# A change to a kernel

A Trainium2 kernel in raw Bass. Each change is traced through the code before it is run; then its result is given, and at the end why.

## The inputs

From the reference program:

~~~python
D_MODEL = 1024
BATCH = 1
SEQ = 256
DEPTH = 2
GRID_W = 64
ROPE_THETA = 500000.0
Q_BLOCK = 128
A_HEADS = 4
A_HEAD_DIM = 64
A_ROT = A_HEAD_DIM // 4
A_Q = A_HEADS * 2 * A_HEAD_DIM
A_K = A_HEADS * 2 * A_HEAD_DIM
A_V = A_HEADS * 2 * A_HEAD_DIM
B_HEADS = 8
B_NOPE = 64
B_ROPE = 32
B_V = 64
B_Q_RANK = 256
B_KV_RANK = 128
C_HEADS = 16
C_HEAD_DIM = 64
C_WIDTH = C_HEADS * C_HEAD_DIM
NA_ROWS = 8
NA_COLS = 16
N_GROUPS = 4
EXPERTS_PER_GROUP = 8
N_EXPERTS = N_GROUPS * EXPERTS_PER_GROUP
TOP_K = 2
D_EXPERT = 512
MOE_BLOCK = 128
DN_ALPHA = (2 * DEPTH) ** 0.25
DN_BETA = (8 * DEPTH) ** -0.25
LN_EPS = 1e-5
RMS_EPS = 1e-6
EVEN_IN = A_Q + A_K + A_V + B_Q_RANK + B_KV_RANK + B_ROPE
EVEN_SPLITS = (A_Q, A_Q + A_K, A_Q + A_K + A_V, A_Q + A_K + A_V + B_Q_RANK,
               A_Q + A_K + A_V + B_Q_RANK + B_KV_RANK)
EVEN_OUT = A_HEADS * 2 * A_HEAD_DIM + B_HEADS * B_V
N_EVEN = (DEPTH + 1) // 2
N_ODD = DEPTH // 2
DEPTH_2 = 1
D_MIX = D_MODEL
D_LRU = D_MIX // 2
def setup_inputs(seed=0):
    out = dict(first_inputs(seed))
    for name, value in second_inputs(seed + 1).items():
        if name != "x":
            out[name + "_2"] = value
    return out
def setup_inputs(seed=0):
    import zlib
    import numpy as np
    out = dict(_drawn_inputs(seed))
    spreads = {}
    factors = {'even_lam_k2': 3.211,
     'even_subln_g': 5.215,
     'even_q_norm_g': 8.0,
     'even_kv_norm_g': 8.0,
     'odd_rel_bias': 23.407,
     'b_router_group': 4.393,
     'b_router_expert': 6.351,
     'lru_gate_a_b_2': 31.081,
     'lru_gate_x_b_2': 8.0,
     'ret_norm_gain_2': 3.044,
     'ffn_conv_b_2': 4.514,
     'lru_norm_gain_2': 2.892,
     'norm2_gain_2': 3.235}
    for name, (base, spread) in spreads.items():
        noise = np.random.default_rng([zlib.crc32(name.encode()), seed]).standard_normal(out[name].shape)
        drawn = base * np.exp(spread * noise) if base else spread * noise
        out[name] = __import__('jax').numpy.asarray(drawn.astype(out[name].dtype))
    for name, factor in factors.items():
        out[name] = (out[name] * factor).astype(out[name].dtype)
    return out
~~~

## The kernel

This version passes the check below. Parts that the changes do not touch are left out, as marked.

~~~python
import math
from contextlib import ExitStack
import numpy as np
import concourse.bass as bass
from concourse import mybir
F32 = mybir.dt.float32
F32R = mybir.dt.float32r
I32 = mybir.dt.int32
ALU = mybir.AluOpType
ACT = mybir.ActivationFunctionType
AX = mybir.AxisListType.X
P = 128
SEQ, D = 256, 1024
T = SEQ // P
C = D // P
DEPTH = 2
# ... lines 17 to 36 left out
ROUTE = GROUPS + EXPERTS
LRU, LRU_T, LRU_CONV = 512, 4, 4
# ... lines 39 to 41 left out
TILES = 4
# ... lines 43 to 82 left out
Q_N1, Q_CW, Q_CB, Q_BA, Q_BX, Q_LAM, Q_LN, Q_N2 = 0, 8, 24, 28, 32, 36, 40, 44
# ... lines 84 to 86 left out
Q_W = Q_KVN + 1
def bass_two_blocks(nc, x, w_in, w_uq, w_ukv, w_o, w_qkv, na_bias, w_o2, ln_rows, rows, cols, w_route,
                    w_gate, w_up, w_down, w_in2, gates, w_out2, ffn_up, ffn_down, table, table2, out):
    with ExitStack() as ctx:
        def sb(name, shape, dt=F32):
            return ctx.enter_context(nc.sbuf_tensor(name, shape, dt))
        def sem(name):
            return ctx.enter_context(nc.semaphore(name))
# ... lines 95 to 110 left out
        COLS = sb("COLS", [P, Q_W])
        WR = sb("WR", [P, DEPTH, C, ROUTE])
# ... lines 113 to 167 left out
        XL, GL, LX, LA = (cut(1024 * i, LRU_T, SEQ) for i in range(4))
        KT2 = cut(4352, L_W)
        rot_c = KT2[:, L_ROT:L_DEC].rearrange("p (s t f) -> p s t f", s=2, t=T)
        GATE = cut(6144, 2, LRU_T * P)
        LI, LT_ = cut(7168, LRU_T, SEQ), cut(8192, LRU_T, SEQ)
# ... lines 173 to 194 left out
        m1, m2, i1, i2, p2, g1, g2 = (stat(T) for _ in range(7))
# ... lines 196 to 198 left out
        spl = [stat(LRU_T) for _ in range(5)]
        spl_series = stat(LRU_T)
        slot_gate = stat(1)
        LOG = sb("LOG", [P, T, ROUTE])
        ONE1, ONE2, ELOG = sb("ONE1", [P, T, EXPERTS]), sb("ONE2", [P, T, EXPERTS]), sb("ELOG", [P, T, EXPERTS])
        RANK, WGT = sb("RANK", [P, T, EXPERTS + 2]), sb("WGT", [P, T, EXPERTS + 2])
# ... lines 205 to 211 stand in the diff
        tr_done, tr_act, tr_dve = sem("tr_done"), sem("tr_act"), sem("tr_dve")
        pj_done, pj_free = sem("pj_done"), [sem("pj_free0"), sem("pj_free1")]
        var_ready, std_ready = sem("var_ready"), sem("std_ready")
        rope_ready, rank_ready, mla_ready, lam_ready, lam_exp = (sem(n) for n in (
            "rope_ready", "rank_normed", "mla_ready", "lam_ready", "lam_exp"))
        d_score, d_nb, d_exp, d_w, d_pt, d_ptc, d_pv, d_o = (sem(n) for n in (
            "d_score_done", "d_nb_ready", "d_exp_done", "d_w_ready", "d_pT_done", "d_pT_copied", "d_pv_done",
            "d_o_copied"))
        d_sq, ao_scale, ao_ready, pool_step, a_rec, a_p0 = (sem(n) for n in (
            "d_squares_done", "ao_scale_ready", "ao_ready", "pool_step", "reciprocal_ready", "prob0_ready"))
        a_score, a_free, a_nb, a_exp, a_p, a_pt, a_ptc, a_pv, a_o = (sem(n) for n in (
            "score_done", "score_free", "nb_ready", "exp_done", "prob_ready", "pT_done", "pT_copied", "pv_done",
            "o_copied"))
        logits_done, r_gmax, r_gexp, r_d, r_p2, r_one, rank_done, r_top, top_done, flag_ready, route_ready = (
            sem(n) for n in ("logits_done", "group_max", "group_exp", "top_gap", "second_exp", "chosen_ready",
                             "rank_done", "rank_top", "top_done", "flag_ready", "route_ready"))
        def signals(tag):
            return {n: sem(f"{tag}_{n}") for n in (
# ... lines 230 to 234 left out
        over_loaded = [sem(f"over{l}_loaded") for l in range(DEPTH)]
        over_free = [sem(f"over{l}_slots_free") for l in range(DEPTH)]
        over_shift = [sem(f"over{l}_shifted") for l in range(DEPTH)]
        acc_done = sem("acc_done")
        xp_ready = sem("x_by_row_ready")
        lru_cvd, lru_gm, lru_g, lru_t, lru_a, lru_sq, lru_sqr, lru_y = (sem(n) for n in (
            "lru_conv", "lru_gate_mm", "lru_gates", "lru_tanh", "lru_decay",
            "lru_squares", "lru_sum", "lru_out"))
        sp_exp, sp_in = sem("softplus_exp"), sem("softplus_in")
        r_rope, r_sc, r_scd, r_o, r_oc, r_y, r_silu, r_gain = (sem(n) for n in (
            "ret_rope", "ret_score", "ret_decayed", "ret_out", "ret_out_copied", "ret_y", "ret_silu", "ret_gate_gain"))
        x_hi, x_lo, w_hi, w_lo, w_used, a_hi, a_lo = (sem(n) for n in (
            "x_high_ready", "x_low_ready", "w_high_ready", "w_low_ready", "w_used", "act_high_ready", "act_low_ready"))
        f_cv0, f_cv, f_act, f_gelu = (sem(n) for n in (
            "ffn_conv0", "ffn_conv", "ffn_act", "ffn_gelu"))
        out_ready, stored = sem("out_ready"), sem("stored")
# ... lines 251 to 256 left out
        def item(src, a, b, used, value):
            items.append((src, slot(len(items), a, b), used, value))
# ... lines 259 to 263 left out
        def split_buffers(name, holes):
            at = [holes[b // 2] % RING * SLOT + b % 2 * 2048 for b in range(TILES)]
            return [tuple(part(f"{name}_{half}{b}", "ring", at[b] + n * 1024, [P, C // TILES, 512])
                          for n, half in enumerate(("high", "low"))) for b in range(TILES)]
        G_EIN, G_UQ, G_UKV, G_EO, G_QKV, G_OO, G_IN2, G_OUT2 = 0, 4, 6, 8, 10, 16, 18, 24
# ... lines 269 to 292 left out
        def split_items(w, order, k0, g_end):
            first, its = len(items), []
            for g, n in enumerate(order):
                if g % (RING - 2) == 0:
                    for _ in range(2):
                        hole(pj_done, 2 * g_end)
                its.append(item(columns(w, n), C, 512, w_lo, k0 + TILES * (g + 1)))
            return (first, first + 1), its
        holes, I_QKV = split_items(w_qkv, QKV, 0, G_OO)
        S_QKV = dict(g0=G_QKV, items=I_QKV, bufs=split_buffers("qkv", holes), k0=0, u0=0, x0=0, free=(acc_done, 1))
        I_OO = out_items(w_o2, G_OO)
        I_MOE.append(expert_items(1))
        K_IN2, U_IN2 = 6 * TILES, 6 * (TILES - 1)
        holes, I_IN2 = split_items(w_in2, IN2, K_IN2, G_OUT2)
        S_IN2 = dict(g0=G_IN2, items=I_IN2, bufs=split_buffers("in2", holes), k0=K_IN2, u0=U_IN2, x0=T,
# ... lines 308 to 310 left out
        I_UP = [item(columns(ffn_up, n), C, 512, w_lo, K_FFN + 4 * n + 4) for n in range(FF2 // 512)]
        I_DN = [item(ffn_down[512 * n:512 * (n + 1), :].rearrange("(c p) f -> p c f", p=P), 4, D, w_lo, K_FFN + FF2_T + 4 * n + 4)
# ... lines 313 to 326 left out
        def split_tile(s, k):
            i = s["items"][k // TILES]
            rows_ = C // TILES
            return i, slot(i, C, 512)[:, k % TILES * rows_:(k % TILES + 1) * rows_, :], s["bufs"][k % TILES]
        def split_used(s, k):
            if k % TILES == TILES - 1:
                return pj_done, 2 * (s["g0"] + k // TILES) + 2
            return w_used, s["u0"] + k // TILES * (TILES - 1) + k % TILES + 1
        TR = {}
# ... lines 336 to 343 left out
            def link(ins):
                n[0] += 1
                ins.then_inc(steps, 1)
                eng.wait_ge(steps, n[0])
            return link
        def rope(e, link, x4, rot, half, heads, tmp):
            for t in range(T):
# ... lines 351 to 358 left out
                e.tensor_tensor(x1, a, b, ALU.subtract)
# ... lines 360 to 365 left out
        def _(sp):
            sp.dma_start(X[:, :, :], x.rearrange("(t p) d -> p t d", p=P)).then_inc(x_loaded, 16)
            sp.dma_start(KT[:, :], table).then_inc(x_loaded, 16)
            def load(i):
                src, view, _, _ = items[i]
                if i >= RING:
                    sp.wait_ge(items[i - RING][2], items[i - RING][3])
                sp.dma_start(view, src).then_inc(slot_loaded[i % RING], 16)
            def load_expert(l, k, e, loaded=None):
                slot_no = ring_item(l, k) % RING
                signal = slot_loaded[slot_no] if loaded is None else loaded
                sp.dma_start(ring[:, slot_no, :], expert_source(l, e, k)).then_inc(signal, 16)
            def load_experts(l, arena_free):
                for n in range(6 * AHEAD):
                    k, e, place = n % 6, n // 6 * 2 + n % 2, n % POOL
                    if n == POOL:
                        sp.wait_ge(flag_ready, l + 1)
                        more = sp.value_load(FLAG[0:1, l:l + 1], min_val=0, max_val=1)
                    if n >= POOL:
                        sp.wait_ge(*expert_used(l, n - POOL))
                    elif place < RING:
                        i = ring_item(l, place)
                        sp.wait_ge(items[i - RING][2], items[i - RING][3])
                    elif place < POOL - 1:
                        sp.wait_ge(pj_done, arena_free)
                    else:
                        sp.wait_ge(logits_done, l + 1)
                    if place < RING:
                        slot_no = ring_item(l, place) % RING
                        sp.dma_start(ring[:, slot_no, :], expert_source(l, e, k))\
                            .then_inc(slot_loaded[slot_no], 16)
                    else:
                        sp.dma_start(FIRST[place - RING], expert_source(l, e, k))\
                            .then_inc(early_loaded[place - RING], 16)
                for k in range(6):
                    sp.wait_ge(*expert_used(l, 6 * AHEAD - POOL + k))
                    load_expert(l, k, AHEAD * 2 + k % 2)
                with sp.Fori(AHEAD + 1, PAIRS) as p:
                    for k in range(6):
                        used = (moe["gate_done"], moe["up_done"], moe["y_done"])[k // 2]
                        sp.wait_ge(used, (p + PAIRS * l) * (2 if k >= 4 else 1))
                        load_expert(l, k, p * 2 + k % 2)
                with sp.If(more > 0):
                    with sp.Fori(0, ROUNDS_MORE) as r:
                        with sp.Fori(0, PAIRS) as p:
                            sp.wait_ge(over_free[l], r * PAIRS + p + 1)
                            for k in range(6):
                                load_expert(l, k, p * 2 + k % 2, over_loaded[l])
                    sp.wait_ge(over_free[l], ROUNDS_MORE * PAIRS + 1)
            for i in I_EIN:
                load(i)
# ... lines 417 to 423 stand in the diff
            for i in I_QKV + I_OO:
                load(i)
                if i == I_QKV[0]:
                    sp.dma_start(G[:, :, :], na_bias).then_inc(bias_loaded, 16)
            load_experts(1, 2 * G_OO + 1)
            for i in I_IN2 + I_OUT2 + I_UP + I_DN:
                load(i)
                if i == I_IN2[1]:
                    sp.dma_start(KT2[:, :], table2).then_inc(table2_loaded, 16)
                    sp.dma_start(GATE[:, :, :], gates).then_inc(table2_loaded, 16)
            for t in range(T):
                sp.wait_ge(out_ready, t + 1)
                sp.dma_start(out[t * P:(t + 1) * P, :], X[:, t, :]).then_inc(stored, 16)
            sp.wait_ge(stored, 16 * T)
        @block.gpsimd
        def _(pool):
            def norm_rows(n):
                pool.dma_start(LNR[:, :, :].rearrange("p a d -> p (a d)"),
                               ln_rows[n, :].partition_broadcast(P)).then_inc(ln_loaded, 16)
            def low_tiles(s, ks):
                for k in ks:
                    _, src, (high, low) = split_tile(s, k)
                    pool.wait_ge(w_hi, s["k0"] + k + 1)
                    nc.gpsimd.tensor_tensor(low[:, :, :], src, high[:, :, :], ALU.subtract).then_inc(w_lo, 1)
# ... lines 448 to 458 left out
            for t in range(T):
                pool.wait_ge(pj_free[t], G_EO)
# ... lines 461 to 466 left out
            for t in range(T):
                nc.gpsimd.tensor_copy(kc4[:, t, :, 0:B_NOPE], kv4[:, t, :, 0:B_NOPE])
                last = nc.gpsimd.tensor_copy(kc4[:, t, :, B_NOPE:B_QK],
# ... lines 470 to 476 stand in the diff
                last = nc.gpsimd.tensor_tensor(ao[t], ao[t], rs_a[:, t, :].unsqueeze(2).broadcast_to([P, A_HEADS, P]),
                                               ALU.mult)
            link(last)
# ... lines 480 to 484 left out
            low_tiles(S_QKV, range(3 * TILES))
            pool.wait_ge(x_ready, 4)
            norm_rows(2)
            low_tiles(S_QKV, range(3 * TILES, 6 * TILES))
# ... lines 489 to 491 left out
                                        ALU.mult).then_inc(a_p0, 1)
            rows_of_x(1)
            next_norm_rows(1, 3)
# ... lines 495 to 501 stand in the diff
                last = nc.gpsimd.tensor_tensor(TOK[:, t, 1536:2048], TOK[:, t, 1536:2048], LNR[:, 0, 0:RET_HEADS * RET_DIM],
                                               ALU.mult)
            last.then_inc(r_gain, 1)
# ... lines 505 to 507 left out
        def _(pe):
            def transposes(name, source, width=P, blocks=None):
                k0, groups = TR[name]
                blocks = 2 * groups if blocks is None else blocks
                for g in range(groups):
                    k = k0 + g
# ... lines 514 to 521 left out
            def transposes_by_token(name, source, ready=None, n0=0, tiles=range(T)):
                k0 = TR[name][0]
                for t in tiles:
                    if ready is not None:
                        pe.wait_ge(ready, n0 + t + 1)
                    for h in range(2):
                        k = k0 + 2 * t + h
# ... lines 529 to 539 left out
            def normed_and_first_chunk(name, source, ready, n0, s):
                for t in range(T):
                    transposes_by_token(name, source, ready, n0, [t])
                    split_project(s, 0, [t])
            def project(g, i, lhsT, rhs, kt, tiles=range(T)):
                pe.wait_ge(*arrived(i))
                for t in tiles:
                    if g >= 2:
                        pe.wait_ge(pj_free[t], g - 1)
# ... lines 549 to 555 left out
            def recurrence_tile(c, t):
                return LX[:, c, t * P:(t + 1) * P]
            def project_out(g0, i, rows=range(C), tile=mixed_tile):
                for t in range(T):
                    for n in range(2):
                        if t == 0:
                            pe.wait_ge(*arrived(i[n]))
                        pe.wait_ge(pj_free[t], g0 + n - 1)
# ... lines 564 to 568 left out
            def project_t(g, i):
                pe.wait_ge(*arrived(i))
                for half in range(2):
                    if g >= 2:
                        pe.wait_ge(pj_free[half], g - 1)
# ... lines 574 to 580 left out
            def split_products(s, j, tiles, target, operands):
                g = s["g0"] + j
                for q in range(TILES):
                    if tiles[0] == 0:
                        pe.wait_ge(w_lo, s["k0"] + TILES * j + q + 1)
                    for t in tiles:
                        if q == 0:
                            pe.wait_ge(pj_free[t], g - 1)
# ... lines 589 to 595 left out
                        if q == TILES - 1:
                            last.then_inc(pj_done, 1)
                    if q < TILES - 1 and tiles[-1] == T - 1:
                        last.then_inc(w_used, 1)
            def split_project(s, j, tiles=range(T)):
                if j == 0:
                    pe.wait_ge(x_lo, s["x0"] + tiles[-1] + 1)
                def operands(t, _, c, bufs):
                    tok = slice(t * P, (t + 1) * P)
                    high, low = (b[:, c % 2, :] for b in bufs)
                    return (XHI[:, c, tok], high), (XHI[:, c, tok], low), (XLO[:, c, tok], high)
                split_products(s, j, tiles, lambda t: [lambda b: b[:, :]], operands)
            def split_project_t(s, j):
                halves = [lambda b: b[:, 0:SEQ], lambda b: b[:, SEQ:2 * SEQ]]
                def operands(half, part_, c, bufs):
                    f = 2 * half + halves.index(part_)
                    high, low = (b[:, c % 2, f * P:(f + 1) * P] for b in bufs)
                    return (high, XHI[:, c, :]), (high, XLO[:, c, :]), (low, XHI[:, c, :])
# ... lines 614 to 673 left out
            def experts(s, n, g, matrix, x_rows, first=False, last_of=None):
# ... lines 675 to 708 left out
                                                    w[e][:, j, 512 * half:512 * half + 512],
                                                    start=(j == 0), stop=(j == FE // P - 1))
                    last.then_inc(s["y_done"], 1)
# ... lines 712 to 717 stand in the diff
                                                start=(c == 0), stop=(c == C - 1))
                last.then_inc(logits_done, 1)
                for b in range(4):
# ... lines 721 to 798 left out
            for t in range(T):
                pe.wait_ge(pj_free[t], G_EO)
# ... lines 801 to 844 left out
            split_project(S_QKV, 5)
            for t in range(2):
                pe.wait_ge(pj_free[t], G_OO)
# ... lines 848 to 854 left out
            transposes_by_token("ln2", X, x_ready, 4)
            transposed("ln2")
            moe_layer(1)
# ... lines 858 to 864 stand in the diff
                for half in range(2):
                    for f in range(2):
                        c = 2 * half + f
# ... lines 868 to 875 stand in the diff
            pe.wait_ge(pj_free[0], G_IN2 + 5)
            pe.wait_ge(lru_sq, 1)
            for c in range(LRU_T):
                last = nc.tensor.matmul(bank[0][:, 0:SEQ], ones, LT_[:, c, :], start=(c == 0), stop=(c == LRU_T - 1))
            last.then_inc(lru_sqr, 1)
            transposed("rqk")
            for h in range(RET_HEADS):
# ... lines 883 to 889 stand in the diff
                pe.wait_ge(r_scd, h + 1)
                if h >= 2:
                    pe.wait_ge(r_oc, h - 1)
# ... lines 893 to 898 left out
            project_out(G_OUT2, I_OUT2, range(LRU_T), recurrence_tile)
# ... lines 900 to 902 left out
            project_out(G_OUT2, I_OUT2, range(LRU_T, C))
            transposes_by_token("n2", XN, xn_ready, 2)
            pe.wait_ge(x_lo, X_FFN + T)
            for f in range(FF2_T):
                pe.wait_ge(w_lo, K_FFN + f + 1)
# ... lines 908 to 924 left out
            for c in range(DOWN_T - WBUF):
                pe.wait_ge(w_lo, K_FFN + FF2_T + c + 1)
# ... lines 927 to 930 left out
            for t in range(T):
                for c in range(DOWN_T - WBUF, DOWN_T):
                    if t == 0:
                        pe.wait_ge(w_lo, K_FFN + FF2_T + c + 1)
# ... lines 935 to 938 left out
        def _(act):
            def evac_transposes(name, dest, width=P, blocks=None, gain=None):
                k0, groups = TR[name]
                blocks = 2 * groups if blocks is None else blocks
                for g in range(groups):
                    k = k0 + g
# ... lines 945 to 956 left out
            def evac_token(name, t, gain=None):
                k = TR[name][0] + 2 * t
                act.wait_ge(tr_done, k + 1)
                src = bank[4 + k % 4][:, :].rearrange("p (c s) -> p c s", s=P)
                if gain is None:
                    last = nc.scalar.copy(XT[:, 0:4, t * P:(t + 1) * P], src)
                else:
                    for c in range(4):
                        last = nc.scalar.activation(XT[:, c, t * P:(t + 1) * P], src[:, c, :], ACT.Copy,
                                                    scale=COLS[:, gain + c:gain + c + 1])
# ... lines 967 to 970 left out
            def evac_chunk(g, dest):
                act.wait_ge(pj_done, 2 * g + 1)
                nc.scalar.copy(dest, bank[g % 2 * 2][:, 0:dest.free_size()].rearrange("p (a b) -> p a b", b=dest.shape[2])
                               if len(dest.shape) == 3 else bank[g % 2 * 2][:, 0:dest.shape[1]]).then_inc(pj_free[0], 1)
            roots = [0]
            def root(v):
                roots[0] += 1
                act.wait_ge(var_ready, roots[0])
                nc.scalar.activation(v, v, ACT.Sqrt).then_inc(std_ready, 1)
# ... lines 980 to 982 left out
            def attention(a0, n, probs, probs_t, scale):
                for i in range(n + 3):
# ... lines 985 to 991 left out
                    if i < n:
# ... lines 993 to 996 left out
                        for t in range(T):
                            src = bank[4 + a % 3][:, t * SEQ:(t + 1) * SEQ] if scale is not None else probs[a % 4][:, t, :]
                            last = nc.scalar.activation(probs[a % 4][:, t, :], src, ACT.Exp, bias=nb[:, a % 4, t:t + 1],
# ... lines 1000 to 1018 left out
            def moe_layer(l):
                act.wait_ge(r_gmax, l + 1)
                for t in range(T):
                    last = nc.scalar.activation(rg[:, t, 0:GROUPS], LOG[:, t, 0:GROUPS], ACT.Exp, bias=gmn[:, t:t + 1],
# ... lines 1023 to 1025 left out
                nc.scalar.activation(p2, p2, ACT.Exp).then_inc(r_p2, 1)
# ... lines 1027 to 1036 left out
            def high_tiles(s, ks):
                for k in ks:
                    i, src, (high, _) = split_tile(s, k)
                    act.wait_ge(*arrived(i))
                    act.wait_ge(*(s["free"] if k < TILES else split_used(s, k - TILES)))
                    nc.scalar.copy(high[:, :, :], src).then_inc(w_hi, 1)
# ... lines 1043 to 1046 left out
            def next_tiles(s, j, evac):
                more = j + 1 < len(s["items"])
                if more:
                    high_tiles(s, range(TILES * (j + 1), TILES * (j + 2) - 1))
                evac()
                if more:
# ... lines 1053 to 1062 stand in the diff
            evac_transposes("c", lambda b, n: CT[:, b, :], blocks=3, gain=lambda b: COLS[:, Q_QN + b:Q_QN + b + 1])
            def d_exps(h):
                for m in range(2):
# ... lines 1066 to 1068 left out
                    for t in range(T):
                        last = nc.scalar.activation(PB[2 * (h % 2) + m][:, t, :],
                                                    bank[4 + 2 * (h % 2) + m][:, t * SEQ:(t + 1) * SEQ], ACT.Exp,
# ... lines 1072 to 1105 left out
            high_tiles(S_QKV, range(2))
            for t in range(T):
                root(var_l[:, t:t + 1])
                if t == 0:
                    high_tiles(S_QKV, range(2, TILES))
                evac_token("ln1", t)
                high_input("ln1", t)
            for n in range(6):
                dest = (OQ if n < 3 else OK)[:, 4 * ((n - 1) % 2):4 * ((n - 1) % 2) + 2, :] if 0 < n < 5 else \
                    OV[:, 0, 512 * (n // 5):512 * (n // 5) + 512]
                next_tiles(S_QKV, n, lambda: evac_chunk(G_QKV + n, dest))
# ... lines 1117 to 1120 left out
            high_tiles(S_IN2, range(2))
            for t in range(T):
                root(var_l[:, t:t + 1])
                root(var_l[:, t:t + 1])
                if t == 0:
                    high_tiles(S_IN2, range(2, TILES))
                evac_token("n1", t, Q_N1)
                high_input("n1", t)
            def evac_2(n):
                evac_chunk(G_IN2 + n, TOK[:, 0, 512 * (IN2[n] - 2):512 * (IN2[n] - 1)])
            next_tiles(S_IN2, 0, lambda: evac_2(0))
            next_tiles(S_IN2, 1, lambda: evac_chunk(G_IN2 + 1, XL[:, 0:2, :]))
            g = G_IN2 + 2
            high_tiles(S_IN2, range(3 * TILES, 4 * TILES - 1))
            act.wait_ge(pj_done, 2 * g + 1)
            nc.scalar.activation(GL[:, 0:2, :], bank[g % 2 * 2][:, :].rearrange("p (a b) -> p a b", b=SEQ),
                                 ACT.Gelu_apprx_tanh).then_inc(pj_free[0], 1)
            act.wait_ge(pj_done, 2 * g + 2)
            act.wait_ge(pj_free[1], g)
            nc.scalar.activation(GL[:, 2:4, :], bank[g % 2 * 2 + 1][:, :].rearrange("p (a b) -> p a b", b=SEQ),
                                 ACT.Gelu_apprx_tanh).then_inc(pj_free[1], 1)
            high_tiles(S_IN2, [4 * TILES - 1])
            for t in range(T):
# ... lines 1144 to 1163 stand in the diff
            root(LI[:, 0, :])
            root(var_h[:, :, :])
            evac_transposes("yr", lambda b, n: MT[:, 4 + b:4 + b + n, :])
            def high_weights(k):
                i, src = ffn_weights(k)
# ... lines 1169 to 1171 left out
                nc.scalar.copy(WHI[k % WBUF][:, :, :], src).then_inc(w_hi, 1)
# ... lines 1173 to 1183 left out
            for f in range(FF2_T + 2):
                if f < FF2_T:
# ... lines 1186 to 1188 left out
                    nc.scalar.activation(CV[f % 4], bank[f % 4][:, 0:SEQ], ACT.Identity,
                                         scale=COLS[:, Q_FW + 2 * FF2_T + f:Q_FW + 2 * FF2_T + f + 1],
                                         bias=COLS[:, Q_FB + f:Q_FB + f + 1]).then_inc(f_cv0, 1)
# ... lines 1192 to 1202 left out
        def _(dve):
            v = nc.vector
            link = counted(dve, dve_step)
            def evac_transposes(name, dest, width=P, blocks=None, gain=None):
                k0, groups = TR[name]
                blocks = 2 * groups if blocks is None else blocks
                for g in range(groups):
                    k = k0 + g
# ... lines 1211 to 1222 left out
            def evac_token(name, t, gain=None):
# ... lines 1224 to 1226 left out
                src = bank[4 + k % 4][:, :].rearrange("p (c s) -> p c s", s=P)
                if gain is None:
                    last = v.tensor_copy(dst, src)
                else:
                    last = v.tensor_tensor(dst, src, COLS[:, gain + 4:gain + 8].unsqueeze(2).broadcast_to([P, 4, P]),
# ... lines 1232 to 1236 left out
            def evac_chunk(g, dest):
                dve.wait_ge(pj_done, 2 * g + 2)
                src = bank[g % 2 * 2 + 1]
                v.tensor_copy(dest, src[:, 0:dest.free_size()].rearrange("p (a b) -> p a b", b=dest.shape[2])
                              if len(dest.shape) == 3 else src[:, 0:dest.shape[1]]).then_inc(pj_free[1], 1)
            def add_out(g0, t, alpha):
                for n in range(2):
                    dve.wait_ge(pj_done, 2 * g0 + 2 * t + n + 1)
                    xs = X[:, t, 512 * n:512 * n + 512]
                    v.scalar_tensor_tensor(xs, xs, alpha, bank[(g0 + n) % 2 * 2 + t][:, :], ALU.mult, ALU.add)\
                        .then_inc(pj_free[t], 1)
                dve.wait_ge(pj_free[t], g0 + 2)
# ... lines 1249 to 1253 left out
            roots = [0]
            def inverse_root(var, out_):
                dve.wait_ge(std_ready, roots[0])
                link(v.reciprocal(out_, var))
            def ask_root(ins):
                roots[0] += 1
                ins.then_inc(var_ready, 1)
            norms = [0]
            def layer_norm(add, then=None, evac=None, low=None):
                for t in range(T):
# ... lines 1264 to 1269 left out
                    if t and low is not None:
                        low(t - 1)
                    link(v.bn_aggr(mv[:, t, :], bst[:, t, :, :].rearrange("p a b -> p (a b)")))
                    ask_root(v.tensor_scalar(var_l[:, t:t + 1], mv[:, t, 1:2], LN_EPS, None, ALU.add))
                    dve.wait_ge(ln_loaded, 16 * (norms[0] + 1))
                    link(v.scalar_tensor_tensor(X[:, t, :], X[:, t, :], mv[:, t, 0:1], LNR[:, 0, :], ALU.subtract, ALU.mult))
# ... lines 1276 to 1285 left out
                if low is not None:
                    low(T - 1)
# ... lines 1288 to 1295 left out
            def low_input(t, x0):
                tok = slice(t * P, (t + 1) * P)
                dve.wait_ge(x_hi, x0 + t + 1)
                v.tensor_tensor(XLO[:, :, tok], XT[:, :, tok], XHI[:, :, tok], ALU.subtract).then_inc(x_lo, 1)
# ... lines 1300 to 1304 left out
            def attention(a0, n, probs, dest, scale, bias):
                for i in range(n + 5):
# ... lines 1307 to 1323 left out
                    if 0 <= i - 1 < n:
                        a = a0 + i - 1
                        dve.wait_ge(a_exp, a + 1)
                        if bias is not None:
                            v.reciprocal(sm[:, a % 4, :], sm[:, a % 4, :]).then_inc(a_rec, 1)
# ... lines 1329 to 1333 left out
                        link(v.reciprocal(sm[:, a % 4, :], sm[:, a % 4, :]))
# ... lines 1335 to 1349 left out
            def experts(s, pair, n, g):
# ... lines 1351 to 1372 left out
                for half in range(2):
                    cols_ = slice(512 * half, 512 * half + 512)
                    dve.wait_ge(s["y_high"], n * 2 + half + 1)
                    v.scalar_tensor_tensor(YLO[:, cols_], bank[6 + half][:, :], slot_gate, YHI[:, cols_].bitcast(F32),
                                           ALU.mult, ALU.subtract).then_inc(s["y_copied"], 1)
            def moe_layer(l, then, evac, low):
# ... lines 1379 to 1403 left out
                v.tensor_tensor(p2, m2, m1, ALU.subtract).then_inc(r_d, 1)
# ... lines 1405 to 1407 left out
                link(v.reciprocal(gw, gsum))
                dve.wait_ge(r_p2, l + 1)
                link(v.tensor_scalar(g2, p2, 1.0, None, ALU.add))
                link(v.reciprocal(g1, g2))
# ... lines 1412 to 1433 left out
                with dve.If(more > 0):
                    s = over[l]
                    dve.wait_ge(moe["gather_hi"], (PAIRS + 1) * (l + 1))
                    with dve.Fori(0, ROUNDS_MORE) as r:
# ... lines 1438 to 1440 left out
                        select(s, 0, 0)
                        first_tokens(s, r * (PAIRS + 1))
                        with dve.Fori(0, PAIRS) as p:
# ... lines 1444 to 1454 stand in the diff
            link(v.tensor_tensor(sq, E[:, :, CQ0:KR0], E[:, :, CQ0:KR0], ALU.mult))
            v.tensor_reduce(var_b[:, :, 0], sq[:, :, 0:Q_RANK], AX, ALU.add)
            link(v.tensor_reduce(var_b[:, :, 1], sq[:, :, Q_RANK:Q_RANK + KV_RANK], AX, ALU.add))
# ... lines 1458 to 1460 left out
                .then_inc(rope_ready, 1)
            inverse_root(var_b[:, :, :], rs_b[:, :, :])
            for t in range(T):
# ... lines 1464 to 1470 stand in the diff
            link(v.tensor_tensor(lt, lam[:, :, 0, :], lam[:, :, 1, :], ALU.mult))
            v.tensor_reduce(lamv, lt, AX, ALU.add).then_inc(lam_ready, 1)
            evac_chunk(G_EIN + 3, E[:, 1, 1024:1536])
            dve.wait_ge(lam_exp, 1)
            link(v.scalar_tensor_tensor(nlam, lamv[:, 1:2], -LAMBDA_INIT, lamv[:, 0:1], ALU.add, ALU.subtract))
            dve.wait_ge(pj_free[0], 4)
            evac_transposes("qk", lambda b, n: QKT[:, b:b + n, :])
            evac_transposes("c", lambda b, n: CT[:, b, :], blocks=3, gain=lambda b: COLS[:, Q_QN + b:Q_QN + b + 1])
# ... lines 1479 to 1485 left out
            def d_weights(h):
                dve.wait_ge(d_exp, 2 * h + 2)
                s4 = dsm[:, h % 2, :, :]
                link(v.reciprocal(s4, s4))
# ... lines 1490 to 1531 left out
            layer_norm(lambda t: add_out(G_OO, t, ALPHA))
            evac_by_token("ln2")
            moe_layer(1, lambda t: normed(t, XN), lambda t: evac_token("n1", t, Q_N1),
# ... lines 1535 to 1546 stand in the diff
            dve.wait_ge(pj_free[1], G_IN2 + 2)
            def tap(j, c):
                return COLS[:, Q_CW + j * LRU_T + c:Q_CW + j * LRU_T + c + 1]
            for c in range(LRU_T):
                last = v.tensor_scalar(LX[:, c, :], XL[:, c, :], tap(3, c), COLS[:, Q_CB + c:Q_CB + c + 1], ALU.mult, ALU.add)
            link(last)
            for j in range(1, LRU_CONV):
                for c in range(LRU_T):
                    last = v.scalar_tensor_tensor(LX[:, c, j:SEQ], XL[:, c, 0:SEQ - j], tap(3 - j, c), LX[:, c, j:SEQ],
                                                  ALU.mult, ALU.add)
                    if j == LRU_CONV - 1:
# ... lines 1558 to 1600 stand in the diff
            for h in range(RET_HEADS):
                dve.wait_ge(r_sc, h + 1)
                v.tensor_tensor(RS[:, h, :], bank[4 + h][:, 0:DEC_W], KT2[:, L_DEC + h * DEC_W:L_DEC + (h + 1) * DEC_W],
                                ALU.mult).then_inc(r_scd, 1)
            inverse_root(LI[:, 0, :], LI[:, 1, :])
            for c in range(LRU_T):
# ... lines 1607 to 1613 stand in the diff
                    .then_inc(r_oc, 1)
            dve.wait_ge(r_oc, RET_HEADS)
            for t in range(T):
# ... lines 1617 to 1625 left out
            for t in range(T):
                for h in range(RET_HEADS):
                    last = v.tensor_scalar(YR[:, t, h * P:(h + 1) * P], YR[:, t, h * P:(h + 1) * P], hmv[:, t, h, 0:1],
                                           rs_h[:, t, h:h + 1], ALU.subtract, ALU.mult)
# ... lines 1630 to 1635 left out
            def low_weights(k):
                dve.wait_ge(w_hi, K_FFN + k + 1)
                v.tensor_tensor(WLO[k % WBUF][:, :, :], ffn_weights(k)[1], WHI[k % WBUF][:, :, :], ALU.subtract)\
                    .then_inc(w_lo, 1)
            def low_products(c):
                dve.wait_ge(a_hi, c + 1)
                v.tensor_tensor(ALO[c % WBUF][:, :], ACTT[:, c, :], AHI[c % WBUF][:, :], ALU.subtract).then_inc(a_lo, 1)
# ... lines 1643 to 1650 left out
            for f in range(FF2_T):
                dve.wait_ge(f_cv0, f + 1)
                for j in (1, 2):
                    wj = COLS[:, Q_FW + (2 - j) * FF2_T + f:Q_FW + (2 - j) * FF2_T + f + 1]
# ... lines 1655 to 1671 left out
            dve.wait_ge(ln_loaded, 16 * 6)
# ... lines 1673 to 1681 left out
def lay_out(i):
# ... lines 1683 to 1709 left out
    gates = np.zeros((P, 2, LRU_T, P), np.float32)
# ... lines 1711 to 1714 left out
    return {
        "x": i["x"][0], "w_in": i["even_w_in"][0], "w_uq": i["even_w_uq"][0], "w_ukv": i["even_w_ukv"][0],
        "w_o": i["even_w_o"][0], "w_qkv": i["odd_w_qkv"][0], "na_bias": bias, "w_o2": i["odd_w_o"][0],
        "ln_rows": ln_rows, "rows": rows, "cols": cols, "w_route": route, "w_gate": i["w_gate"], "w_up": i["w_up"],
        "w_down": i["w_down"], "w_in2": i["w_in_2"][0], "gates": gates.reshape(P, 2, LRU_T * P),
# ... lines 1720 to 1736 left out
~~~

## The check

Each version is built for the chip and then run in the instruction-level simulator with its race detector on. The run must end, and the outputs must be finite and agree with the reference within bounds. A version can fail by a data race, a semaphore race, a deadlock, NaN or inf, wrong values, a read of memory that it has not written, or a refusal by the build. The simulator fills memory that was never written with NaN and refuses most reads of bytes that still belong to an earlier tile.

## Change 1, to the kernel above

~~~diff
--- before.py
+++ after.py
@@ -205,7 +205,7 @@
         x_loaded, const_loaded, table2_loaded, bias_loaded = (sem(n) for n in (
             "x_loaded", "const_loaded", "table2_loaded", "bias_loaded"))
         early_loaded = [sem(f"early_loaded{i}") for i in range(EARLY)]
-        ln_loaded = sem("ln_loaded")
+        ln_loaded, route_loaded = sem("ln_loaded"), sem("route_loaded")
         slot_loaded = [sem(f"slot_loaded{i}") for i in range(RING)]
         x_ready, xn_ready = sem("x_ready"), sem("xn_ready")
         dve_step = sem("dve_step")
@@ -417,7 +417,7 @@
                 if i == 0:
                     sp.dma_start(COLS[:, :], cols).then_inc(const_loaded, 16)
                     sp.dma_start(ROWS[:, :], rows[0, :].partition_broadcast(P)).then_inc(const_loaded, 16)
-            sp.dma_start(WR[:, :, :, :], w_route).then_inc(const_loaded, 16)
+            sp.dma_start(WR[:, :, :, :], w_route).then_inc(route_loaded, 16)
             for i in [I_UQ, I_UKV] + I_EO:
                 load(i)
             load_experts(0, 2 * G_EO + 1)
@@ -470,7 +470,7 @@
                                              E[:, t, KR0:EVEN_IN].unsqueeze(1).broadcast_to([P, B_HEADS, B_ROPE]))
             last.then_inc(mla_ready, 1)
             pool.wait_ge(ao_scale, 1)
-            pool.wait_ge(const_loaded, 48)
+            pool.wait_ge(const_loaded, 32)
             sub = ROWS[:, R_SUB:R_SUB + P].unsqueeze(1).broadcast_to([P, A_HEADS, P])
             ao = [AO[:, t, :].rearrange("p (h e) -> p h e", h=A_HEADS) for t in range(T)]
             for t in range(T):
@@ -495,7 +495,6 @@
             low_tiles(S_IN2, range(3 * TILES))
             pool.wait_ge(x_ready, 8)
             norm_rows(4)
-            low_tiles(S_IN2, range(3 * TILES, 6 * TILES))
             pool.wait_ge(r_silu, 1)
             pool.wait_ge(ln_loaded, 16 * 5)
             for t in range(T):
@@ -712,6 +711,7 @@
                 if last_of is not None:
                     scatter(s, n).then_inc(last_of, 1)
             def moe_layer(l):
+                pe.wait_ge(route_loaded, 16)
                 for t in range(T):
                     for c in range(C):
                         last = nc.tensor.matmul(bank[4][:, t * 64:t * 64 + ROUTE], x_tile(c, t), WR[:, l, c, :],
@@ -858,7 +858,6 @@
             normed_and_first_chunk("n1", XN, xn_ready, 0, S_IN2)
             for n in range(1, 3):
                 split_project_t(S_IN2, n)
-            split_project(S_IN2, 3)
             pe.wait_ge(table2_loaded, 32)
             pe.wait_ge(lru_cvd, LRU_T)
             for m in range(2):
@@ -868,8 +867,9 @@
                         last = nc.tensor.matmul(bank[4 + 2 * m + half][:, f * SEQ:(f + 1) * SEQ],
                                                 GATE[:, m, c * P:(c + 1) * P], LX[:, c, :], start=True, stop=True)
                     last.then_inc(lru_gm, 1)
+            split_project(S_IN2, 3)
             split_project(S_IN2, 4)
-            split_project(S_IN2, 5, [0])
+            split_project(S_IN2, 5)
             pe.wait_ge(r_rope, 1)
             pe.wait_ge(lru_g, 4)
             transposes("rqk", lambda b, t: TOK[:, t, b * P:(b + 1) * P])
@@ -883,7 +883,6 @@
                 nc.tensor.matmul(bank[4 + h][:, 0:SEQ], RQK[:, 4 + h, 0:P], RQK[:, h, :], start=True, stop=True)
                 nc.tensor.matmul(bank[4 + h][:, SEQ:DEC_W], RQK[:, 4 + h, P:SEQ], RQK[:, h, P:SEQ],
                                  start=True, stop=True).then_inc(r_sc, 1)
-            split_project(S_IN2, 5, [1])
             pe.wait_ge(pj_free[0], G_OUT2)
             pe.wait_ge(pj_free[1], G_OUT2)
             for h in range(RET_HEADS):
@@ -1053,10 +1052,13 @@
                     high_tiles(s, [TILES * (j + 2) - 1])
             evac_by_token("x")
             for g, n in enumerate(EIN):
+                if g == 1:
+                    act.wait_ge(sp_in, 1)
+                    nc.scalar.activation(spl[1], spl[1], ACT.Exp).then_inc(sp_exp, 1)
                 if g == 3:
                     root(var_b[:, :, :])
                 evac_chunk(G_EIN + g, E[:, 0, 512 * n:min(512 * n + 512, EVEN_IN)])
-            act.wait_ge(const_loaded, 48)
+            act.wait_ge(const_loaded, 32)
             act.wait_ge(lam_ready, 1)
             nc.scalar.activation(lamv, lamv, ACT.Exp).then_inc(lam_exp, 1)
             evac_transposes("qk", lambda b, n: QKT[:, b:b + n, :])
@@ -1144,20 +1146,20 @@
                 act.wait_ge(pj_free[t], G_IN2 + 1)
                 last = nc.scalar.activation(TOK[:, t, 1536:2048], TOK[:, t, 1536:2048], ACT.Silu)
             last.then_inc(r_silu, 1)
-            act.wait_ge(sp_in, 1)
-            nc.scalar.activation(spl[1], spl[1], ACT.Exp).then_inc(sp_exp, 1)
-            next_tiles(S_IN2, 3, lambda: evac_2(3))
-            act.wait_ge(sp_in, 2)
             for c in range(LRU_T):
                 for m, dst in ((0, LA), (1, LI)):
                     act.wait_ge(lru_gm, 2 * m + c // 2 + 1)
                     last = nc.scalar.activation(dst[:, c, :], bank[4 + 2 * m + c // 2][:, c % 2 * SEQ:(c % 2 + 1) * SEQ],
                                                 ACT.Tanh, scale=0.5, bias=spl[3 + m][:, c:c + 1])
                 last.then_inc(lru_g, 1)
+            high_tiles(S_IN2, [4 * TILES])
             act.wait_ge(lru_t, 1)
             nc.scalar.activation(LT_[:, :, :], LA[:, :, :], ACT.Tanh, scale=-1.0).then_inc(lru_a, 1)
             nc.scalar.activation(LA[:, :, :], LA[:, :, :], ACT.Exp).then_inc(lru_a, 1)
+            high_tiles(S_IN2, [4 * TILES + 1, 4 * TILES + 2])
             root(LT_[:, :, :])
+            evac_2(3)
+            high_tiles(S_IN2, [5 * TILES - 1])
             next_tiles(S_IN2, 4, lambda: evac_2(4))
             evac_2(5)
             evac_transposes("rqk", lambda b, n: RQK[:, b:b + n, :])
@@ -1444,11 +1446,36 @@
                             experts(s, p, r * PAIRS + p, r * (PAIRS + 1) + p)
                 dve.wait_ge(acc_done, l + 1)
                 layer_norm(add_experts, then, evac, low)
+            def softplus_input():
+                ll = COLS[:, Q_LAM:Q_LAM + LRU_T]
+                link(v.tensor_scalar(spl[0], ll, -1.0, 0.0, ALU.mult, ALU.max))
+                link(v.tensor_scalar(spl[1], ll, -1.0, None, ALU.mult))
+                v.tensor_tensor(spl[1], spl[1], ll, ALU.min).then_inc(sp_in, 1)
+                v.tensor_scalar(spl[3], COLS[:, Q_BA:Q_BA + LRU_T], 0.5, None, ALU.mult)
+                v.tensor_scalar(spl[4], COLS[:, Q_BX:Q_BX + LRU_T], 0.5, None, ALU.mult).then_inc(sp_in, 1)
+            def softplus_of_lambda():
+                dve.wait_ge(sp_exp, 1)
+                link(v.tensor_scalar(spl[2], spl[1], 2.0, None, ALU.add))
+                link(v.reciprocal(spl[2], spl[2]))
+                link(v.tensor_tensor(spl[1], spl[1], spl[2], ALU.mult))
+                link(v.tensor_tensor(spl[2], spl[1], spl[1], ALU.mult))
+                ser = spl_series
+                link(v.tensor_scalar(ser, spl[2], 1.0 / 19, 1.0 / 17, ALU.mult, ALU.add))
+                for k in (15, 13, 11, 9, 7, 5, 3, 1):
+                    link(v.tensor_tensor(ser, ser, spl[2], ALU.mult))
+                    link(v.tensor_scalar(ser, ser, 1.0 / k, None, ALU.add))
+                link(v.tensor_tensor(ser, ser, spl[1], ALU.mult))
+                link(v.scalar_tensor_tensor(spl[0], ser, 2.0, spl[0], ALU.mult, ALU.add))
+                link(v.tensor_scalar(spl[0], spl[0], -4.0, None, ALU.mult))
             v.memset(RANK[:, :, :], -1.0)
             link(v.memset(WGT[:, :, :], 0.0))
             evac_by_token("x")
             for g, n in enumerate(EIN[0:3]):
                 evac_chunk(G_EIN + g, E[:, 1, 512 * n:min(512 * n + 512, EVEN_IN)])
+                if g == 0:
+                    dve.wait_ge(const_loaded, 32)
+                    softplus_input()
+                    softplus_of_lambda()
             dve.wait_ge(pj_free[0], 3)
             dve.wait_ge(pj_free[1], 3)
             sq = SQA[:, :, 0:Q_RANK + KV_RANK]
@@ -1464,7 +1491,7 @@
                 v.tensor_scalar(E[:, t, CQ0:CKV0], E[:, t, CQ0:CKV0], rs_b[:, t, 0:1], None, ALU.mult)
                 last = v.tensor_scalar(E[:, t, CKV0:KR0], E[:, t, CKV0:KR0], rs_b[:, t, 1:2], None, ALU.mult)
             last.then_inc(rank_ready, 1)
-            dve.wait_ge(const_loaded, 48)
+            dve.wait_ge(const_loaded, 32)
             dve.wait_ge(rope_ready, 1)
             lam = ROWS[:, R_LAM:R_LAM + 4 * A_DIM].rearrange("p (a b f) -> p a b f", a=2, b=2)
             lt = ROT[3][:, 0:2 * A_DIM].rearrange("p (a f) -> p a f", a=2)
@@ -1535,12 +1562,12 @@
                       lambda t: low_input(t, T))
             def evac_2(n):
                 evac_chunk(G_IN2 + n, TOK[:, 1, 512 * (IN2[n] - 2):512 * (IN2[n] - 1)])
-            ll = COLS[:, Q_LAM:Q_LAM + LRU_T]
-            link(v.tensor_scalar(spl[0], ll, -1.0, 0.0, ALU.mult, ALU.max))
-            link(v.tensor_scalar(spl[1], ll, -1.0, None, ALU.mult))
-            v.tensor_tensor(spl[1], spl[1], ll, ALU.min).then_inc(sp_in, 1)
-            v.tensor_scalar(spl[3], COLS[:, Q_BA:Q_BA + LRU_T], 0.5, None, ALU.mult)
-            v.tensor_scalar(spl[4], COLS[:, Q_BX:Q_BX + LRU_T], 0.5, None, ALU.mult).then_inc(sp_in, 1)
+            def low_tiles(s, ks):
+                for k in ks:
+                    _, src, (high, low) = split_tile(s, k)
+                    dve.wait_ge(w_lo, s["k0"] + k)
+                    dve.wait_ge(w_hi, s["k0"] + k + 1)
+                    v.tensor_tensor(low[:, :, :], src, high[:, :, :], ALU.subtract).then_inc(w_lo, 1)
             evac_2(0)
             evac_chunk(G_IN2 + 1, XL[:, 2:4, :])
             dve.wait_ge(pj_free[0], G_IN2 + 2)
@@ -1558,43 +1585,37 @@
                         last.then_inc(lru_cvd, 1)
                 if j < LRU_CONV - 1:
                     link(last)
-            dve.wait_ge(sp_exp, 1)
-            link(v.tensor_scalar(spl[2], spl[1], 2.0, None, ALU.add))
-            link(v.reciprocal(spl[2], spl[2]))
-            link(v.tensor_tensor(spl[1], spl[1], spl[2], ALU.mult))
-            link(v.tensor_tensor(spl[2], spl[1], spl[1], ALU.mult))
-            ser = spl_series
-            link(v.tensor_scalar(ser, spl[2], 1.0 / 19, 1.0 / 17, ALU.mult, ALU.add))
-            for k in (15, 13, 11, 9, 7, 5, 3, 1):
-                link(v.tensor_tensor(ser, ser, spl[2], ALU.mult))
-                link(v.tensor_scalar(ser, ser, 1.0 / k, None, ALU.add))
-            link(v.tensor_tensor(ser, ser, spl[1], ALU.mult))
-            link(v.scalar_tensor_tensor(spl[0], ser, 2.0, spl[0], ALU.mult, ALU.add))
-            link(v.tensor_scalar(spl[0], spl[0], -4.0, None, ALU.mult))
-            dve.wait_ge(pj_free[1], G_IN2 + 3)
-            evac_2(3)
+            low_tiles(S_IN2, range(3 * TILES, 4 * TILES))
             dve.wait_ge(lru_g, LRU_T)
             for c in range(LRU_T):
                 last = v.tensor_scalar(LA[:, c, :], LA[:, c, :], 1.0, spl[0][:, c:c + 1], ALU.add, ALU.mult)
             last.then_inc(lru_t, 1)
             link(v.tensor_scalar(LI[:, :, :], LI[:, :, :], 0.5, 0.5, ALU.mult, ALU.add))
             link(v.tensor_tensor(LI[:, :, :], LI[:, :, :], LX[:, :, :], ALU.mult))
+            low_tiles(S_IN2, [4 * TILES])
             dve.wait_ge(lru_a, 2)
             link(v.tensor_tensor(XL[:, :, :], LA[:, :, :], LA[:, :, :], ALU.mult))
             ask_root(v.scalar_tensor_tensor(LT_[:, :, :], XL[:, :, :], 1.0, LT_[:, :, :], ALU.add, ALU.mult))
+            low_tiles(S_IN2, [4 * TILES + 1, 4 * TILES + 2])
+            dve.wait_ge(pj_free[1], G_IN2 + 3)
+            evac_2(3)
+            dve.wait_ge(std_ready, roots[0])
+            link(v.tensor_tensor(LI[:, :, :], LI[:, :, :], LT_[:, :, :], ALU.mult))
+            for c in range(LRU_T):
+                last = v.tensor_tensor_scan(LX[:, c, :], LA[:, c, :], LI[:, c, :], 0.0, ALU.mult, ALU.add)
+            link(last)
+            low_tiles(S_IN2, [5 * TILES - 1])
+            link(v.tensor_tensor(LX[:, :, :], LX[:, :, :], GL[:, :, :], ALU.mult))
+            v.tensor_tensor(LT_[:, :, :], LX[:, :, :], LX[:, :, :], ALU.mult).then_inc(lru_sq, 1)
+            low_tiles(S_IN2, range(5 * TILES, 6 * TILES - 1))
             evac_2(4)
+            low_tiles(S_IN2, [6 * TILES - 1])
             dve.wait_ge(pj_free[0], G_IN2 + 5)
             dve.wait_ge(pj_free[1], G_IN2 + 5)
             dve.wait_ge(table2_loaded, 32)
             rope(v, link, TOK[:, :, 0:1024].rearrange("p t (h f) -> p t h f", f=RET_DIM), rot_c, RET_DIM // 2, 8, ROT2)\
                 .then_inc(r_rope, 1)
-            dve.wait_ge(std_ready, roots[0])
-            link(v.tensor_tensor(LI[:, :, :], LI[:, :, :], LT_[:, :, :], ALU.mult))
-            for c in range(LRU_T):
-                last = v.tensor_tensor_scan(LX[:, c, :], LA[:, c, :], LI[:, c, :], 0.0, ALU.mult, ALU.add)
-            link(last)
-            link(v.tensor_tensor(LX[:, :, :], LX[:, :, :], GL[:, :, :], ALU.mult))
-            v.tensor_tensor(LT_[:, :, :], LX[:, :, :], LX[:, :, :], ALU.mult).then_inc(lru_sq, 1)
+            evac_2(5)
             evac_transposes("rqk", lambda b, n: RQK[:, b:b + n, :])
             dve.wait_ge(lru_sqr, 1)
             ask_root(v.tensor_scalar(LI[:, 0, :], bank[0][:, 0:SEQ], 1.0 / LRU, RMS_EPS, ALU.mult, ALU.add))
@@ -1607,7 +1628,6 @@
                 last = v.scalar_tensor_tensor(LX[:, c, :], LX[:, c, :], COLS[:, Q_LN + c:Q_LN + c + 1], LI[:, 1, :],
                                               ALU.mult, ALU.mult)
             last.then_inc(lru_y, 1)
-            evac_2(5)
             for h in range(RET_HEADS):
                 dve.wait_ge(r_o, h + 1)
                 v.tensor_copy(YR[:, :, h * P:(h + 1) * P], bank[4 + h % 2][:, 0:SEQ].rearrange("p (t e) -> p t e", t=T))\
~~~

### Trace

1. The diff, hunk by hunk.
 - Semaphores: `route_loaded` is new.
 - SP: the `WR` DMA now signals `route_loaded`, so `const_loaded` tops out at 32.
 - Pool: the `const_loaded` wait becomes 32, and S_IN2 low tiles 12..23 are removed.
 - PE: `moe_layer` waits `route_loaded` 16. The gate matmuls (banks 4..7) precede chunk 3. Chunk 5 is whole and stands before the `rqk` transposes.
 - ACT: the softplus Exp on `spl[1]` moves to g == 1 of EIN, and its `const_loaded` wait is 32. The `sp_in` 2 wait is gone. High tiles 16..19 are spread between the tanh, exp and root steps.
 - DVE: the softplus arithmetic moves to after EIN chunk 0. DVE gets its own `low_tiles` for tiles 12..23. The scan and `lru_sq` move ahead of `rope`, and `evac_2(5)` moves ahead of `rqk`.

2. `const_loaded`. The COLS and ROWS DMAs each add 16. Can 32 be reached with one of them unfinished? The third DMA no longer feeds the semaphore, so 32 needs all increments of both. The Trainium skill's DMA page says only the full count means that the data landed, and 32 is the full count here. The printed waits of 48 are all changed to 32. `WR` is read at `moe_layer`, after `route_loaded` 16, and that value stays satisfied for layer 1.

3. Early softplus, possible cycle. DVE evacuates EIN chunk 0 (`pj_done` 2), waits `const_loaded` 32, raises `sp_in` to 1 and then 2, and waits `sp_exp` 1. ACT evacuates chunk 0, then at g == 1 waits `sp_in` 1 and runs Exp. SP issues COLS and ROWS at i == 0, right after the first load. None of these needs chunk 1, so no cycle forms.

4. Data inside the softplus. `spl[1]` is negated under `link`, then min writes it with `sp_in`. Exp rewrites it, and `sp_exp` guards the next read. Each in-place step on `ser` is linked, and the final `spl[0]` multiply is linked. The scalars are separate `stat` allocations; the body of `stat` is left out.

5. The tanh reads `spl[3+m]` as bias, yet the `sp_in` 2 wait is gone. Are those writes ordered? ACT waits `lru_gm`; PE raised it after `lru_cvd`; DVE raised that from convolution instructions far behind the `spl[4]` write. DVE is strict FIFO in the skill, and dozens of linked operations complete in between: `link` waits for `dve_step` on instructions issued after `spl[4]`. That chain orders both writes.

6. Within S_IN2, `w_lo` now has two producers. K_IN2 = 24. Pool raises it to 36 with tiles 0..11. DVE for k = 12 does `dve.wait_ge(w_lo, s["k0"] + k)`, i.e. 36, before adding 37. For k = 16 it waits 40, and for k = 23 it waits 47 and makes 48. Pool has no printed increment after 36. Can any wait be met by different increments? Each value has a single possible producer, including the SP slot waits 28, 32, ..., 48. The FFN low weights follow on DVE from 48, where the 24 tiles of each of the two inputs end.

7. Tile buffers. High tile k waits `split_used(k - 4)`: k = 12 waits `w_used` 18+7 = 25; k = 15 waits `pj_done` 2*20+2 = 42; k = 16 waits `w_used` 28; k = 19 waits `pj_done` 44; k = 23 waits 46. DVE's low write waits `w_hi` k0+k+1, which follows that PE release and the arrival of the ring slot. The overwrite of low and the read of `src` are therefore ordered. The operands are SBUF and the same subtraction form as `low_weights`, legal on VectorE.

8. Cycle check through the new middle.
 - ACT copies tiles 12..15 before silu; each needs only chunk 2.
 - DVE finishes the convolution from chunk 1, then makes low 12..15.
 - PE runs the gates on `lru_cvd` 4, then chunk 3.
 - ACT tanh needs the gates; high 16 needs chunk 3, q = 0, which needs `w_lo` 37, already issued by DVE before its `lru_g` wait.
 - DVE raises `lru_t`, then low 16 takes high 16, which stands before ACT's `lru_t` wait.
 - ACT raises `lru_a` to 2, then high 17 and 18 (`w_used` 29 and 30). DVE asks for the root before low 17 and 18, and ACT's root follows its high 18. Neither blocks the other.

9. Last trips. Both engines evacuate chunk 3. High 19 waits `pj_done` 44. DVE waits `std_ready`, which ACT raised before `evac_2(3)`, then scans and does low 19. Chunk 4 can start q = 0..2 with `w_lo` 41..43, giving `w_used` 31..33 for high 20..22. DVE's low 20..22 come before its `evac_2(4)`, ACT's before its own. High and low 23 come after chunk 4, matching on both engines. PE runs chunk 5, then waits `r_rope`; DVE's rope needs only chunk 4 evacuated. `evac_2(5)` then finds chunk 5 done or underway without needing `rqk`.

10. Banks. Chunks 2..5 are g = 20..23: banks 0/1, 2/3, 0/1, 2/3. Chunk 4 waits `pj_free` 21, which covers the Gelu reads of banks 0/1. Chunk 5 waits 22, covering chunk 3. The `ones` matmul into bank 0 waits `pj_free[0]` 23, so chunk 4 has left it. Does it meet chunk 5? That one is in banks 2 and 3. Gate matmuls in banks 4..7 wait `lru_cvd`, behind DVE's n1 evacuation and, through `pj_free[0]` 20, ACT's. The `rqk` transposes wait `lru_g` 4, so the tanh reads are over.

11. Recurrence buffers. `LI` times `LT_` follows `std_ready`. The scan overwrites `LX` after the PE gates read it (`lru_g`) and after the linked `LI*LX`. `GL` was written by ACT before its `lru_a` signals. `LT_` as squares is written after the linked read. `LA`, `LI`, `LT_`, `KT2` and `GATE` occupy disjoint arena ranges: 3072..4096, 7168..8192, 8192..9216, from 4352, and from 6144. Root counts pair in the order `LT_`, `LI[:, 0]`, `var_h` on both engines.

12. The riskiest new access is DVE's increment of `w_lo` behind Pool's, closed by `dve.wait_ge(w_lo, s["k0"] + k)`. The bias read in step 5 is next, closed through `lru_cvd` and `lru_gm`. The remaining doubt is an unseen `const_loaded` wait or semaphore total, which the printed lines do not show to fail. The forecast is a clean run.

Verdict before the run: it passes the check (chance of passing: 87 in 100).

### Result

The version passed the check. It also gave the right result on a Trainium2 chip.

## Why change 1 passed

A near version failed with a semaphore race:

~~~text
SemaphoreRace: DVE (I-6897) waits for semaphore $101 const_loaded >= 32, which can be met by SP (I-90) (incremented it to 16), SP (I-91) (incremented it to 32) and also by SP (I-91) (incremented it to 32), SP (I-95) (incremented it to 48): on hardware the wait may pass after either.
~~~

From that version to this one:

~~~diff
--- before.py
+++ after.py
@@ -206,5 +206,5 @@
             "x_loaded", "const_loaded", "table2_loaded", "bias_loaded"))
         early_loaded = [sem(f"early_loaded{i}") for i in range(EARLY)]
-        ln_loaded = sem("ln_loaded")
+        ln_loaded, route_loaded = sem("ln_loaded"), sem("route_loaded")
         slot_loaded = [sem(f"slot_loaded{i}") for i in range(RING)]
         x_ready, xn_ready = sem("x_ready"), sem("xn_ready")
@@ -418,5 +418,5 @@
                     sp.dma_start(COLS[:, :], cols).then_inc(const_loaded, 16)
                     sp.dma_start(ROWS[:, :], rows[0, :].partition_broadcast(P)).then_inc(const_loaded, 16)
-            sp.dma_start(WR[:, :, :, :], w_route).then_inc(const_loaded, 16)
+            sp.dma_start(WR[:, :, :, :], w_route).then_inc(route_loaded, 16)
             for i in [I_UQ, I_UKV] + I_EO:
                 load(i)
@@ -471,5 +471,5 @@
             last.then_inc(mla_ready, 1)
             pool.wait_ge(ao_scale, 1)
-            pool.wait_ge(const_loaded, 48)
+            pool.wait_ge(const_loaded, 32)
             sub = ROWS[:, R_SUB:R_SUB + P].unsqueeze(1).broadcast_to([P, A_HEADS, P])
             ao = [AO[:, t, :].rearrange("p (h e) -> p h e", h=A_HEADS) for t in range(T)]
@@ -712,4 +712,5 @@
                     scatter(s, n).then_inc(last_of, 1)
             def moe_layer(l):
+                pe.wait_ge(route_loaded, 16)
                 for t in range(T):
                     for c in range(C):
@@ -1051,11 +1052,12 @@
                     high_tiles(s, [TILES * (j + 2) - 1])
             evac_by_token("x")
-            act.wait_ge(sp_in, 1)
-            nc.scalar.activation(spl[1], spl[1], ACT.Exp).then_inc(sp_exp, 1)
             for g, n in enumerate(EIN):
+                if g == 1:
+                    act.wait_ge(sp_in, 1)
+                    nc.scalar.activation(spl[1], spl[1], ACT.Exp).then_inc(sp_exp, 1)
                 if g == 3:
                     root(var_b[:, :, :])
                 evac_chunk(G_EIN + g, E[:, 0, 512 * n:min(512 * n + 512, EVEN_IN)])
-            act.wait_ge(const_loaded, 48)
+            act.wait_ge(const_loaded, 32)
             act.wait_ge(lam_ready, 1)
             nc.scalar.activation(lamv, lamv, ACT.Exp).then_inc(lam_exp, 1)
@@ -1469,9 +1471,10 @@
             link(v.memset(WGT[:, :, :], 0.0))
             evac_by_token("x")
-            dve.wait_ge(const_loaded, 32)
-            softplus_input()
-            softplus_of_lambda()
             for g, n in enumerate(EIN[0:3]):
                 evac_chunk(G_EIN + g, E[:, 1, 512 * n:min(512 * n + 512, EVEN_IN)])
+                if g == 0:
+                    dve.wait_ge(const_loaded, 32)
+                    softplus_input()
+                    softplus_of_lambda()
             dve.wait_ge(pj_free[0], 3)
             dve.wait_ge(pj_free[1], 3)
@@ -1489,5 +1492,5 @@
                 last = v.tensor_scalar(E[:, t, CKV0:KR0], E[:, t, CKV0:KR0], rs_b[:, t, 1:2], None, ALU.mult)
             last.then_inc(rank_ready, 1)
-            dve.wait_ge(const_loaded, 48)
+            dve.wait_ge(const_loaded, 32)
             dve.wait_ge(rope_ready, 1)
             lam = ROWS[:, R_LAM:R_LAM + 4 * A_DIM].rearrange("p (a b f) -> p a b f", a=2, b=2)
~~~

The easiest place to break was the early constants wait. `softplus_input()` reads `COLS` right after EIN chunk 0, so DVE needs `dve.wait_ge(const_loaded, 32)` there.

In the near version three DMAs raised `const_loaded`: `COLS`, `ROWS` and `WR`. The message says the wait for 32 can be met by I-90 and I-91, or by I-91 and I-95. By their order in the code these are likely `COLS`, `ROWS` and `WR`. On the second path the `COLS` data need not have landed. The Trainium skill's DMA page gives the rule: DMAs of one queue are not completed in order, and only the full increments mean that the data landed.

This version sends `WR` to `route_loaded`, so 32 is the whole total of `const_loaded` and needs both remaining DMAs in full. The three later waits drop from 48 to 32, since 48 is no longer reached. `pe.wait_ge(route_loaded, 16)` at the head of `moe_layer` guards the router weights under their new semaphore. The kernel before the change was safe with three DMAs because its printed waits asked for 48, the full total.

Moving the softplus behind EIN chunk 0 changes when the wait runs. It does not remove the ambiguity.

The trace in hindsight. Step 2 decided it: with `WR` moved away, 32 is the full count. It is the very point of the near version's message, though step 12 ranked the second `w_lo` producer as riskier. The recount agrees: `w_lo` hands over at 24 + 12 = 36, high tile 12 waits `w_used` 25, and tiles 15, 19 and 23 wait `pj_done` 42, 44 and 46. Step 4 left `stat` open because its body is left out, and step 12 left open an unseen `const_loaded` wait. The simulator's pass settles both for the checker; the correct chip run shows no harm there. The dropped `sp_in` 2 wait, closed in step 5 through `lru_cvd` and `lru_gm`, raised no report either.

To carry over. When a wait is moved earlier onto a partial count of a semaphore that several DMAs raise, check whether another subset of those DMAs can reach the count. If one DMA is given its own semaphore, check that every old total is lowered and that its reader waits on the new one.
